# A change to a kernel

A Trainium2 kernel in Tile. Each change is traced through the code before it is run; then its result is given, and at the end why.

## The inputs

From the reference program:

~~~python
D_MODEL = 1024
BATCH = 1
SEQ = 256
DEPTH = 2
HEAD_DIM = 64
MLA_HEADS = 6
MLA_NOPE = 64
MLA_ROPE = 32
MLA_V = 64
MLA_QK = MLA_NOPE + MLA_ROPE
Q_LORA = 256
KV_LORA = 128
SWA_HEADS = 6
SWA_KV_HEADS = 2
SWA_GROUP = SWA_HEADS // SWA_KV_HEADS
WINDOW = 128
SB_HEADS = 4
BLOCK = 128
NUM_BUCKETS = 32
MAX_DISTANCE = 128
D_FF = 2816
ROPE_THETA = 10000.0
EPS = 1e-6
MLA_WIDTH = MLA_HEADS * MLA_V
SWA_WIDTH = SWA_HEADS * HEAD_DIM
SB_WIDTH = SB_HEADS * HEAD_DIM
D_MIX = MLA_WIDTH + SWA_WIDTH + SB_WIDTH
IN_SIZES = (Q_LORA, KV_LORA, MLA_ROPE,
            SWA_HEADS * HEAD_DIM, SWA_KV_HEADS * HEAD_DIM, SWA_KV_HEADS * HEAD_DIM,
            3 * SB_HEADS * HEAD_DIM)
D_IN = Q_LORA + KV_LORA + MLA_ROPE + (SWA_HEADS + 2 * SWA_KV_HEADS) * HEAD_DIM + 3 * SB_HEADS * HEAD_DIM
kernel_name = "hybrid_mla_swa_stickbreak_macaron"
_drawn_inputs = setup_inputs
def setup_inputs(seed: int = 0) -> dict:
    key = jax.random.key(seed)
    ks = jax.random.split(key, 24)
    f32 = jnp.float32
    def nrm(k, shape, scale):
        return jax.random.normal(k, shape, f32) * scale
    def gain(k, shape):
        return 1.0 + 0.1 * jax.random.normal(k, shape, f32)
    x = jax.random.normal(ks[0], (BATCH, SEQ, D_MODEL), f32)
    c = jax.random.normal(ks[1], (BATCH, D_MODEL), f32)
    offset = jax.random.randint(ks[2], (BATCH, 1), 0, 4096, dtype=jnp.int32)
    positions = offset + jnp.arange(SEQ, dtype=jnp.int32)[None, :]
    return {
        "x": x,
        "c": c,
        "positions": positions,
        "rel_bias": nrm(ks[3], (NUM_BUCKETS, SWA_HEADS), 0.5),
        "norm_g": gain(ks[4], (DEPTH, 3, D_MODEL)),
        "w_mod": nrm(ks[5], (DEPTH, D_MODEL, 9 * D_MODEL), 0.5 * D_MODEL ** -0.5),
        "b_mod": nrm(ks[6], (DEPTH, 9 * D_MODEL), 0.02),
        "w_ffn1_gu": nrm(ks[7], (DEPTH, D_MODEL, 2 * D_FF), D_MODEL ** -0.5),
        "w_ffn1_down": nrm(ks[8], (DEPTH, D_FF, D_MODEL), D_FF ** -0.5),
        "w_in": nrm(ks[9], (DEPTH, D_MODEL, D_IN), D_MODEL ** -0.5),
        "q_a_norm": gain(ks[10], (DEPTH, Q_LORA)),
        "kv_a_norm": gain(ks[11], (DEPTH, KV_LORA)),
        "w_uq": nrm(ks[12], (DEPTH, Q_LORA, MLA_HEADS * MLA_QK), Q_LORA ** -0.5),
        "w_ukv": nrm(ks[13], (DEPTH, KV_LORA, MLA_HEADS * (MLA_NOPE + MLA_V)), KV_LORA ** -0.5),
        "mla_q_norm": gain(ks[14], (DEPTH, MLA_QK)),
        "mla_k_norm": gain(ks[15], (DEPTH, MLA_QK)),
        "swa_q_norm": gain(ks[16], (DEPTH, HEAD_DIM)),
        "swa_k_norm": gain(ks[17], (DEPTH, HEAD_DIM)),
        "sinks": nrm(ks[18], (DEPTH, SWA_HEADS), 0.5),
        "out_norm": gain(ks[19], (DEPTH, D_MIX)),
        "w_out": nrm(ks[20], (DEPTH, D_MIX, D_MODEL), D_MIX ** -0.5),
        "w_ffn2_gu": nrm(ks[21], (DEPTH, D_MODEL, 2 * D_FF), D_MODEL ** -0.5),
        "w_ffn2_down": nrm(ks[22], (DEPTH, D_FF, D_MODEL), D_FF ** -0.5),
    }
def setup_inputs(seed=0):
    import zlib
    import numpy as np
    out = dict(_drawn_inputs(seed))
    spreads = {}
    factors = {'q_a_norm': 5.026,
     'mla_q_norm': 5.45,
     'mla_k_norm': 5.632,
     'swa_q_norm': 4.911,
     'swa_k_norm': 5.381,
     'sinks': 34.649}
    for name, (base, spread) in spreads.items():
        noise = np.random.default_rng([zlib.crc32(name.encode()), seed]).standard_normal(out[name].shape)
        drawn = base * np.exp(spread * noise) if base else spread * noise
        out[name] = __import__('jax').numpy.asarray(drawn.astype(out[name].dtype))
    for name, factor in factors.items():
        out[name] = (out[name] * factor).astype(out[name].dtype)
    return out
~~~

## The kernel

This version passes the check below. Parts that the changes do not touch are left out, as marked.

~~~python
from contextlib import ExitStack
import concourse.bass as bass
import concourse.tile as tile
from concourse import mybir
from concourse._compat import with_exitstack
F32 = mybir.dt.float32
F32R = mybir.dt.float32r
BF16 = mybir.dt.bfloat16
I32 = mybir.dt.int32
U8 = mybir.dt.uint8
AF = mybir.ActivationFunctionType
ALU = mybir.AluOpType
AX = mybir.AxisListType
P = 128
T = 256
D = 1024
KD = 8
# ... lines 18 to 27 left out
def split_const(v, parts, bits):
    import math
    out = []
    for _ in range(parts):
# ... lines 32 to 34 left out
        out.append(c)
        v -= c
    return out
def two_pi_parts():
# ... lines 39 to 42 left out
    for _ in range(5):
# ... lines 44 to 46 left out
        out.append(float(c))
        v -= c
    return out
@with_exitstack
def trunk_kernel(ctx: ExitStack, tc: tile.TileContext, x, c, positions, rel_bias, norm_g, w_mod, b_mod,
                 w_ffn1_gu, w_ffn1_down, w_in, q_a_norm, kv_a_norm, w_uq, w_ukv, mla_q_norm, mla_k_norm,
                 swa_q_norm, swa_k_norm, sinks, out_norm, w_out, w_ffn2_gu, w_ffn2_down, consts, out):
    nc = tc.nc
    ACT, DVE, POOL, PE, SP = nc.scalar, nc.vector, nc.gpsimd, nc.tensor, nc.sync
# ... lines 56 to 62 stand in the diff
    ps = ctx.enter_context(tc.tile_pool(name="ps", bufs=4, space=bass.MemoryType.PSUM))
    def pmm():
        return ps.tile([P, 512], F32, tag="mm", name="mm")
    def pacc():
        return ps.tile([P, 512], F32, tag="acc", name="acc")
    cst = const.tile([P, 2 * P + 16], F32, name="cst")
    SP.dma_start(cst, consts)
    ident = cst[:, 0:P]
    tri = cst[:, P:2 * P]
    freqs = cst[:, 2 * P:2 * P + 16]
    x_raw = raw_p.tile([P, 2, D], F32, tag="raw", name="x_raw")
    SP.dma_start(x_raw, x.rearrange("o (b p) d -> p (o b) d", p=P))
    rows = raw_p.tile([P, 3 * P], F32, tag="raw", name="rows")
# ... lines 76 to 101 left out
    nones = const.tile([P, P], F32, name="nones")
    DVE.memset(nones, -1.0)
    ntri = const.tile([P, P], F32, name="ntri")
    DVE.tensor_scalar(ntri, tri, -1.0, None, op0=ALU.mult)
    nhalf = const.tile([P, 16], F32, name="nhalf")
    DVE.memset(nhalf, -0.5)
    ident_b = const.tile([P, P], BF16, name="ident_b")
    DVE.tensor_copy(ident_b, ident)
    mq_b = const.tile([P, P], BF16, name="mq_b")
    DVE.tensor_scalar(mq_b, tri, -1.0, -NEG, op0=ALU.add, op1=ALU.mult)
    mk_b = const.tile([P, P], BF16, name="mk_b")
    DVE.tensor_scalar(mk_b, tri, NEG, None, op0=ALU.mult)
    triT = const.tile([P, P], F32, name="triT")
    tt_ps = pmm()
    PE.transpose(tt_ps[:, 0:P], tri, ident)
    DVE.tensor_copy(triT, tt_ps[:, 0:P])
    ntriT = const.tile([P, P], F32, name="ntriT")
    DVE.tensor_scalar(ntriT, triT, -1.0, 1.0, op0=ALU.mult, op1=ALU.add)
    gtm = const.tile([P, P], U8, name="gtm")
    DVE.tensor_scalar(gtm, tri, 0.5, None, op0=ALU.is_lt)
# ... lines 122 to 126 left out
    for i, r in enumerate((r1, r2, r3)):
        n = (78, 128, 24)[i]
        o = (0, 78, 206)[i]
        cp = pmm()
        PE.transpose(cp[:, 0:n], r[0:n], ident[0:n, 0:n])
        DVE.tensor_copy(cols[:, o:o + n], cp[:, 0:n])
    cond = const.tile([P, 8], F32, name="cond")
    ACT.activation(cond, cols[:, 0:8], AF.Silu)
    c_ng = cols[:, 8:56].rearrange("p (l n r) -> p l n r", l=2, n=3)
    c_on = cols[:, 56:72].rearrange("p (l r) -> p l r", l=2)
    c_qa = cols[:, 72:76].rearrange("p (l r) -> p l r", l=2)
    c_kva = cols[:, 76:78]
    c_bm = cols[:, 78:222].rearrange("p (l v r) -> p l v r", l=2, v=9)
    c_mq = cols[:, 222:224]
    c_mk = cols[:, 224:226]
    c_sq = cols[:, 226:228]
# ... lines 143 to 150 stand in the diff
        ACT.activation(sq, xT[:, d], AF.Square)
        if d:
            DVE.tensor_tensor(ssum, ssum, sq, op=ALU.add)
    for d in range(KD):
        tp = pmm()
        for b in range(2):
            PE.transpose(tp[:, b * P:(b + 1) * P], x_raw[:, b, d * P:(d + 1) * P], ident)
        DVE.tensor_copy(xT[:, d], tp[:, 0:T])
        accum_square(d)
    modc = const.tile([P, 2, 9, 8], F32, name="modc")
    def mod_finish(l, v, m, s, d):
        DVE.tensor_tensor(m, s, c_bm[:, l, v, d], op=ALU.add)
        if v in (1, 4, 7):
            DVE.scalar_tensor_tensor(m, m, 1.0, c_ng[:, l, v // 3, d], op0=ALU.add, op1=ALU.mult)
        elif v in (2, 8):
            DVE.tensor_scalar(m, m, 0.5, None, op0=ALU.mult)
    def mod_accumulate(macc, mr, k):
        if k == 0:
            DVE.tensor_scalar(macc, mr, cond[:, 0:1], None, op0=ALU.mult)
        else:
            DVE.scalar_tensor_tensor(macc, mr, cond[:, k:k + 1], macc, op0=ALU.mult, op1=ALU.add)
    def mod_vec(l, v):
        macc = mod_p.tile([P, D], F32, tag="macc", bufs=1, name="macc")
        for k in range(KD):
            mr = mod_p.tile([P, D], F32, tag="mraw", name="mraw")
            SP.dma_start(mr, w_mod[l, k * P:(k + 1) * P, v * D:(v + 1) * D])
            mod_accumulate(macc, mr, k)
            yield
        mp = pmm()
        for d in range(KD):
            PE.matmul(mp[:, d:d + 1], macc[:, d * P:(d + 1) * P], ones[:, 0:1], start=True, stop=True)
        mod_finish(l, v, modc[:, l, v], mp[:, 0:KD], slice(0, KD))
        yield
    def mod_slices(l, v, d):
        mr = raw_p.tile([P, KD, 2, P], F32, tag="raw", name="mraw2")
        for i in range(2):
            c0 = (v + i) * D + d * P
            SP.dma_start(mr[:, :, i], w_mod[l, :, c0:c0 + P].rearrange("(k p) c -> p k c", p=P))
        macc = wk.tile([P, 2, P], F32, tag="gg", name="macc2")
        for k in range(KD):
            mod_accumulate(macc, mr[:, k], k)
        mp = pacc()
        for i in range(2):
            PE.matmul(mp[:, i:i + 1], macc[:, i], ones[:, 0:1], start=True, stop=True)
        for i in range(2):
            mod_finish(l, v + i, modc[:, l, v + i, d:d + 1], mp[:, i:i + 1], slice(d, d + 1))
    def unit(src, shape, perm=False):
        n = 1
        for e in shape:
            n *= e
        raw = raw_p.tile([P, n], F32, tag="raw", name="raw")
        pat = {2: "p (a b) -> p a b", 3: "p (a b c) -> p a b c"}[len(shape)]
        kw = dict(zip("abc", shape))
        rw = raw.rearrange(pat, **kw)
        if len(shape) == 3:
            for i in range(shape[1]):
# ... lines 207 to 274 stand in the diff
            for u in range(KD // kn):
# ... lines 276 to 283 stand in the diff
                    for a in range(2):
# ... lines 285 to 292 stand in the diff
                f = f0 + t
                if f % 2 == 0:
                    gt[f // 2] = g_p.tile([P, 2, 2, T], F32R, tag="g", name="g")
                g = gt[f // 2][:, f % 2]
                sg = wk.tile([P, T], F32, tag="sg", name="sg")
                ACT.activation(sg, banks[t][:, 0:T], AF.Silu)
                gg = wk.tile([P, T], F32, tag="gg", name="gg")
                DVE.tensor_tensor(gg, sg, banks[t][:, T:2 * T], op=ALU.mult)
                ACT.activation(g[:, 0], gg, AF.Copy)
                DVE.tensor_tensor(g[:, 1], gg, g[:, 0].bitcast(F32), op=ALU.subtract)
        def opening(d):
            mod_slices(0, 0, d)
            t = wk.tile([P, T], F32, tag="sg", name="nt")
            DVE.tensor_scalar(t, xa[:, d], modc[:, 0, 1, d:d + 1], modc[:, 0, 0, d:d + 1], op0=ALU.mult, op1=ALU.add)
            ACT.activation(hh[:, d], t, AF.Copy)
            DVE.tensor_tensor(hl[:, d], t, hh[:, d].bitcast(F32), op=ALU.subtract)
        acc = []
        def dn():
            j = min(gt)
            if not acc:
                acc.extend(pacc() for _ in range(4))
            w = unit(wd[j * 2 * P:(j + 1) * 2 * P].rearrange("(k p) c -> p k c", p=P), (2, D))
            g = gt.pop(j)
# ... lines 316 to 322 stand in the diff
            f0 += G
        for _ in bg:
            pass
        while gt:
            dn()
    bias = const.tile([P, 6, 2, P], F32, name="bias")
    ropet = const.tile([P, 2, 2, 2, 64], F32, name="ropet")
    def rope_tables():
        with tc.tile_pool(name="rt", bufs=1) as rp:
# ... lines 332 to 341 left out
            r = rp.tile(n, F32, name="rr")
            parts = two_pi_parts()
            src = ang
            for _ in range(2):
# ... lines 346 to 349 left out
                DVE.tensor_tensor(kb, kf, ka, op=ALU.subtract)
                for cc in parts:
                    for kk in (ka, kb):
                        DVE.scalar_tensor_tensor(r, kk, -cc, src, op0=ALU.mult, op1=ALU.add)
# ... lines 354 to 356 left out
            cs = rp.tile([P, 2, 2, 16], F32, name="cs")
# ... lines 358 to 371 left out
    def bias_table(bp):
# ... lines 373 to 396 left out
        DVE.tensor_tensor(rel, rel, rl, op=ALU.add)
        dt = bp.tile([P, 16, 6], F32, name="dt")
        DVE.tensor_tensor(dt, tab[:, 1:32:2], tab[:, 0:32:2], op=ALU.subtract)
        relf = rel.rearrange("p b k -> p (b k)")
        yield
        def flat(a):
            return a.rearrange("p h b k -> p h (b k)")
        def select(lo, n, dst):
            if n == 2:
                ind = bp.tile([P, T], F32, tag="ind", bufs=2, name="ind")
                DVE.tensor_scalar(ind, relf, BUCKET_START[lo] - 0.5, None, op0=ALU.is_ge)
                for h in range(6):
                    ACT.activation(flat(dst)[:, h], ind, AF.Identity, bias=tab[:, lo, h:h + 1],
                                   scale=dt[:, lo // 2, h:h + 1])
                yield
                return
            yield from select(lo, n // 2, dst)
            other = bp.tile([P, 6, 2, P], F32, tag=f"lv{n}", name="other")
            yield from select(lo + n // 2, n // 2, other)
            mask = bp.tile([P, T], U8, tag="mask", bufs=2, name="mask")
            DVE.tensor_scalar(mask, relf, BUCKET_START[lo + n // 2 - 1] - 0.5, None, op0=ALU.is_ge)
            for g in range(2):
# ... lines 419 to 421 left out
                yield
        yield from select(0, 32, bias)
        mq = bp.tile([P, P], F32, name="mq")
        DVE.tensor_scalar(mq, tri, -1.0, -NEG, op0=ALU.add, op1=ALU.mult)
        DVE.tensor_tensor(bias[:, :, 0], bias[:, :, 0],
                          mq.rearrange("p (o k) -> p o k", o=1).to_broadcast([P, 6, P]), op=ALU.add)
        yield
    def weave(chains):
        live = [[] for _ in chains]
        while any(chains) or any(live):
            for c, v in zip(chains, live):
                if c and len(v) < 2:
                    v.append(c.pop(0))
                for g in list(v):
# ... lines 436 to 441 stand in the diff
        gv = ap.tile([P, 2, 3], F32, name="gv")
        gr = ap.tile([P, 2, 3], F32, name="gr")
        def heads3(a):
            return a.rearrange("p (h d) -> p h d", h=3)
        def spread(a, n):
            return a.rearrange("p (h o) -> p h o", o=1).to_broadcast([P, a.shape[-1], n])
        def over_heads(a, n):
            return a.rearrange("p (o d) -> p o d", o=1).to_broadcast([P, n, a.shape[-1]])
        def natural(c0, n, nu):
            if 2 * n <= 512:
                bank = pacc()
                banks = [bank[:, 0:n], bank[:, n:2 * n]]
            else:
                banks = [pacc()[:, 0:n] for _ in range(2)]
            shared = 2 * n <= 512
            step = KD // nu
            for u in range(nu):
                wh, wl = unit(wi[:, u * step:(u + 1) * step, c0:c0 + n], (step, n))
                for b in range(2):
# ... lines 461 to 469 stand in the diff
            for u in range(2):
                wh, wl = unit(wi[:, u * 4:(u + 1) * 4, c0:c0 + n * P], (4, n * P), perm)
                for i in range(n):
# ... lines 473 to 479 stand in the diff
            for b in range(2):
                jk = aw.tile([P, 384], F32, tag="pr", name="junk")
                ACT.activation(jk[:, 0:z - a], o_nat[:, b, a:z], AF.Square, accum_out=gss[:, b, gi:gi + 1])
            DVE.tensor_scalar(gv[:, :, gi], gss[:, :, gi], 1.0 / (z - a), EPS, op0=ALU.mult, op1=ALU.add)
            POOL.tensor_tensor(gr[:, :, gi], gv[:, :, gi], nhalf[:, 0:2], op=ALU.pow)
            for b in range(2):
                DVE.tensor_scalar(o_nat[:, b, a:z], o_nat[:, b, a:z], gr[:, b, gi:gi + 1], None, op0=ALU.mult)
            for d in range(a // P, z // P):
                tp = pmm()
                for b in range(2):
                    PE.transpose(tp[:, b * P:(b + 1) * P], o_nat[:, b, d * P:(d + 1) * P], ident)
                g = c_on[:, l, d:d + 1]
# ... lines 492 to 497 stand in the diff
        cT = ap.tile([P, 3, T], F32, tag="s4", name="cT")
        for b in range(2):
            ACT.activation(rawl[:, b], lat[b], AF.Copy)
        for i in range(3):
            tp = pmm()
            for b in range(2):
                PE.transpose(tp[:, b * P:(b + 1) * P], rawl[:, b, i * P:(i + 1) * P], ident)
            g = c_qa[:, l, i:i + 1] if i < 2 else c_kva[:, l:l + 1]
            ACT.activation(cT[:, i], tp[:, 0:T], AF.Copy, scale=g)
        small = raw_p.tile([P, 1920], F32, tag="raw", name="small")
# ... lines 508 to 511 left out
        for b in range(2):
            for i, (a, z) in enumerate(((0, 256), (256, 384), (384, 416))):
                jk = aw.tile([P, 256], F32, tag="pr", name="junk")
                ACT.activation(jk[:, 0:z - a], rawl[:, b, a:z], AF.Square, accum_out=lss[:, i, b:b + 1])
        lv = ap.tile([P, 2, 2], F32, name="lv")
        DVE.tensor_scalar(lv[:, 0], lss[:, 0], 1.0 / 256, EPS, op0=ALU.mult, op1=ALU.add)
        DVE.tensor_scalar(lv[:, 1], lss[:, 1], 1.0 / 128, EPS, op0=ALU.mult, op1=ALU.add)
        lr = ap.tile([P, 2, 2], F32, name="lr")
        POOL.tensor_tensor(lr, lv, nhalf[:, 0:4].rearrange("p (a b) -> p a b", a=2), op=ALU.pow)
        lr2 = ap.tile([P, 2, 2], F32, name="lr2")
        DVE.tensor_tensor(lr2, lr, lr, op=ALU.mult)
        qcat = ap.tile([P, 2, 6, 96], F32, tag="s1", name="qcat")
        kcat = ap.tile([P, 2, 6, 96], F32, tag="s2", name="kcat")
# ... lines 525 to 527 left out
        def rope(dst, src, tb, n, nm):
            ta = aw.tile([P, n, 32], F32, tag="ropa" + nm, name="ropa")
            t2 = aw.tile([P, n, 32], F32, tag="ropb" + nm, name="ropb")
            DVE.tensor_tensor(ta, src, over_heads(tb[:, 0:32], n), op=ALU.mult)
            DVE.tensor_tensor(t2[:, :, 0:16], src[:, :, 16:32], over_heads(tb[:, 32:48], n), op=ALU.mult)
            DVE.tensor_tensor(t2[:, :, 16:32], src[:, :, 0:16], over_heads(tb[:, 48:64], n), op=ALU.mult)
            DVE.tensor_tensor(dst, ta, t2, op=ALU.add)
        for b in range(2):
# ... lines 536 to 545 left out
                sq = aw.tile([P, 3, 64], F32, tag="pr", name="ksq")
# ... lines 547 to 556 left out
            for hf in range(2):
                hs = slice(hf * 3, hf * 3 + 3)
                DVE.tensor_tensor(kcat[:, b, hs, 0:64], kps[hf][:, :, 0:64], spread(rkn[:, hs], 64), op=ALU.mult)
            DVE.tensor_tensor(kcat[:, b, :, 64:96], kr.to_broadcast([P, 6, 32]), spread(rk, 32), op=ALU.mult)
        for b in range(2):
            for hf in range(2):
                hs = slice(hf * 3, hf * 3 + 3)
                qp = pmm()
                for k in range(2):
                    PE.matmul(qp[:, 0:288], cT[:, k, b * P:(b + 1) * P], wuq[:, k, hf * 288:(hf + 1) * 288],
                              start=k == 0, stop=k == 1)
                q3 = heads3(qp[:, 0:288])
                ACT.activation(qcat[:, b, hs, 0:64], q3[:, :, 0:64], AF.Copy)
                rope(qcat[:, b, hs, 64:96], q3[:, :, 64:96], ropet[:, l, 0, b], 3, "q")
                sq = aw.tile([P, 3, 96], F32, tag="pr", name="qsq")
                ACT.activation(sq, q3, AF.Square)
                DVE.tensor_reduce(qss[:, b, hs], sq, axis=AX.X, op=ALU.add)
# ... lines 574 to 576 left out
        DVE.tensor_scalar(qv, qv, EPS, None, op0=ALU.add)
# ... lines 578 to 585 left out
        kT = ap.tile([96, 6, T], F32, name="kT")
        for h2 in range(3):
            for src, dst in ((kcat, kT), (qcat, qT)):
                tp = pmm()
                for i in range(2):
                    for b in range(2):
                        PE.transpose(tp[0:96, (i * 2 + b) * P:(i * 2 + b + 1) * P], src[:, b, h2 * 2 + i], ident)
                o = dst[:, h2 * 2:h2 * 2 + 2].rearrange("p h t -> p (h t)")
                if dst is qT:
# ... lines 595 to 600 stand in the diff
        kss2 = ap.tile([P, 2, 2], F32, name="kss2")
        for b in range(2):
            for h in range(2):
                jk = aw.tile([P, 64], F32, tag="pr", name="junk")
                ACT.activation(jk, ksv[b][:, h * 64:(h + 1) * 64], AF.Square, accum_out=kss2[:, b, h:h + 1])
            ACT.activation(vs[:, b], ksv[b][:, P:2 * P], AF.Copy)
        kv2 = ap.tile([P, 4], F32, name="kv2")
        DVE.tensor_scalar(kv2, kss2.rearrange("p b h -> p (b h)"), 1.0 / 64, EPS, op0=ALU.mult, op1=ALU.add)
        rk2 = ap.tile([P, 4], F32, name="rk2")
        POOL.tensor_tensor(rk2, kv2, nhalf[:, 0:4], op=ALU.pow)
        for b in range(2):
            DVE.tensor_tensor(kn[:, b].rearrange("p (h d) -> p h d", h=2),
                              ksv[b][:, 0:P].rearrange("p (h d) -> p h d", h=2), spread(rk2[:, 2 * b:2 * b + 2], 64),
                              op=ALU.mult)
        tp = pmm()
        for b in range(2):
            PE.transpose(tp[:, b * P:(b + 1) * P], kn[:, b], ident)
        ksT = ap.tile([P, T], F32, name="ksT")
        ACT.activation(ksT, tp[:, 0:T], AF.Copy)
# ... lines 620 to 624 left out
        for i in range(3):
            ACT.activation(sqs[:, i], qps[i], AF.Square)
            ACT.activation(qsT[:, i], qps[i], AF.Copy, scale=gs)
        rp = pmm()
        for b in range(2):
            for i in range(3):
                PE.matmul(rp[:, (b * 3 + i) * 2:(b * 3 + i) * 2 + 2], sqs[:, i, b * P:(b + 1) * P], sel2, start=True,
                          stop=True)
        rv = ap.tile([P, 2, 2, 3], F32, name="rv")
        DVE.tensor_scalar(rv.rearrange("p b s i -> p b i s"),
                          rp[:, 0:12].rearrange("p (b i s) -> p b i s", b=2, i=3), 1.0 / 64, EPS, op0=ALU.mult,
                          op1=ALU.add)
# ... lines 637 to 639 left out
        DVE.tensor_scalar(rqs, rqs, 0.125, None, op0=ALU.mult)
# ... lines 641 to 645 left out
        def mla_group(b, h0, ph):
            nk = (b + 1) * P
            hs = slice(h0, h0 + ph)
            sp = pmm()
# ... lines 650 to 657 left out
            pr = aw.tile([P, 512], F32, tag="pr", name="pr")
# ... lines 659 to 668 left out
            pT = aw.tile([P, 512], F32, tag="pT", name="pT")
# ... lines 670 to 685 left out
        def swa_group(b, s):
            rr = slice(s * 64, (s + 1) * 64)
            hs = slice(s * 3, s * 3 + 3)
            sb = aw.tile([P, 3, P], F32, tag="sb", name="sb")
            for kb in ((b - 1, b) if b else (b,)):
                sp = pmm()
# ... lines 692 to 695 left out
                if kb != b:
                    sc = dst = aw.tile([P, 3, P], F32, tag="pU", name="sc")
# ... lines 698 to 701 left out
            if b:
                DVE.copy_predicated(sb, over_heads(gtm, 3), sc)
            yield
            DVE.tensor_reduce(smx[:, b, hs], sb, axis=AX.X, op=ALU.max)
            DVE.tensor_tensor(smx[:, b, hs], smx[:, b, hs], sink[:, l, hs], op=ALU.max)
            DVE.tensor_scalar(snm[:, b, hs], smx[:, b, hs], -1.0, None, op0=ALU.mult)
            DVE.tensor_tensor(esk[:, b, hs], sink[:, l, hs], smx[:, b, hs], op=ALU.subtract)
            pr = aw.tile([P, 512], F32, tag="pr", name="pr")
            for i in range(3):
                h = s * 3 + i
                ACT.activation(pr[:, i * P:(i + 1) * P], sb[:, i], AF.Exp, bias=snm[:, b, h:h + 1],
                               accum_out=ssm[:, b, h:h + 1])
            ACT.activation(esk[:, b, hs], esk[:, b, hs], AF.Exp)
            DVE.tensor_tensor(ssm[:, b, hs], ssm[:, b, hs], esk[:, b, hs], op=ALU.add)
            DVE.reciprocal(srs[:, b, hs], ssm[:, b, hs])
            yield
            tp = pmm()
            for i in range(3):
                PE.transpose(tp[:, i * P:(i + 1) * P], pr[:, i * P:(i + 1) * P], ident)
            tp3 = tp[:, 0:384].rearrange("p (i k) -> p i k", i=3)
            pT = aw.tile([P, 512], F32, tag="pT", name="pT")
            pT3 = pT[:, 0:384].rearrange("p (i k) -> p i k", i=3)
            if b:
                DVE.tensor_tensor(pT3, tp3, over_heads(triT, 3), op=ALU.mult)
                pU = aw.tile([P, 3, P], F32, tag="pU", name="pU")
                DVE.tensor_tensor(pU, tp3, over_heads(ntriT, 3), op=ALU.mult)
            else:
                ACT.activation(pT[:, 0:384], tp[:, 0:384], AF.Copy)
            yield
            opv = pmm()
            for i in range(3):
                o = opv[:, i * 64:(i + 1) * 64]
                PE.matmul(o, pT3[:, i], vs[:, b, rr], start=True, stop=b == 0)
                if b:
                    PE.matmul(o, pU[:, i], vs[:, 0, rr], start=False, stop=True)
            DVE.tensor_tensor(heads3(o_nat[:, b, 384 + s * 192:384 + (s + 1) * 192]), heads3(opv[:, 0:192]),
                              spread(srs[:, b, hs], 64), op=ALU.mult)
# ... lines 739 to 805 stand in the diff
    def every(it, n):
        it = (1 for _ in it)
        while True:
            for _ in range(n):
# ... lines 810 to 816 stand in the diff
    ap = aw = None
    for l in range(DEPTH):
        if l == 0:
            with tc.tile_pool(name="bt", bufs=1) as bp:
                ffn(l, 0, w_ffn1_gu[l], w_ffn1_down[l], (l, 1),
                    every(chain(mod_vec(l, 4), mod_vec(l, 3), mod_vec(l, 2), bias_table(bp)), 10))
# ... lines 823 to 837 stand in the diff
    ov = out.rearrange("o (b p) d -> p (o b) d", p=P)
    for b in range(2):
        ot = raw_p.tile([P, D], F32, tag="raw", name="ot")
        for hf in range(2):
            tp = pmm()
            for j in range(4):
                PE.transpose(tp[:, j * P:(j + 1) * P], xT[:, hf * 4 + j, b * P:(b + 1) * P], ident)
            if hf:
                ACT.activation(ot[:, hf * 512:(hf + 1) * 512], tp, AF.Copy)
# ... lines 847 to 859 left out
def kernel(**inputs):
# ... lines 861 to 868 left out
    for name, a in ins:
        arrays[f"in_{name}_dram"] = a
        args.append(nc.dram_tensor(f"in_{name}_dram", a.shape, _mybir.dt.from_np(a.dtype), kind="ExternalInput").ap())
    for i, (shape, dtype) in enumerate(_OUTS):
        dt = _mybir.dt.from_np(_np.dtype(dtype))
        args.append(nc.dram_tensor(f"out_{i}_dram", shape, dt, kind="ExternalOutput").ap())
# ... lines 875 to 879 left out
~~~

## The check

Each version is built for the chip and then run in the instruction-level simulator with its race detector on. The run must end, and the outputs must be finite and agree with the reference within bounds. A version can fail by a data race, a semaphore race, a deadlock, NaN or inf, wrong values, a read of memory that it has not written, or a refusal by the build. The simulator fills memory that was never written with NaN and refuses most reads of bytes that still belong to an earlier tile. Tile gives a tile its slot at its first write; tiles of one tag take their slots in the order in which the code first writes them, while other ready work may be reordered; a deadlock over slots is found when the kernel is built.

## Change 1, to the kernel above

~~~diff
--- before.py
+++ after.py
@@ -56,7 +56,7 @@
     const = ctx.enter_context(tc.tile_pool(name="const", bufs=1))
     res = ctx.enter_context(tc.tile_pool(name="res", bufs=1))
     raw_p = ctx.enter_context(tc.tile_pool(name="raw", bufs=4))
-    hl_p = ctx.enter_context(tc.tile_pool(name="hl", bufs=3))
+    hl_p = ctx.enter_context(tc.tile_pool(name="hl", bufs=5))
     mod_p = ctx.enter_context(tc.tile_pool(name="mod", bufs=2))
     wk = ctx.enter_context(tc.tile_pool(name="wk", bufs=2))
     g_p = ctx.enter_context(tc.tile_pool(name="g", bufs=3))
@@ -143,8 +143,9 @@
     c_sk = cols[:, 228:230]
     xT = res.tile([P, KD, T], F32, name="xT")
     xa = res.tile([P, KD, T], F32, name="xa")
-    hh = res.tile([P, KD, T], F32R, name="hh")
-    hl = res.tile([P, KD, T], F32R, name="hl")
+    h_hi = res.tile([P, KD, T + 2], F32R, name="h_hi")
+    h_lo = res.tile([P, KD, T + 2], F32R, name="h_lo")
+    hh, hl = h_hi[:, :, 0:T], h_lo[:, :, 0:T]
     ssum = res.tile([P, T], F32, name="ssum")
     def accum_square(d):
         sq = ssum if d == 0 else wk.tile([P, T], F32, tag="sq", name="sq")
@@ -207,68 +208,116 @@
                 SP.dma_start(rw[:, :, i], src[:, :, i])
         else:
             SP.dma_start(rw, src)
-        hi = hl_p.tile([P, n], F32R, tag="hi", name="hi")
-        lo = hl_p.tile([P, n], F32R, tag="lo", name="lo")
-        if perm:
-            rv = raw.rearrange("p (k s i d) -> p s k i d", s=2, i=3, d=64)
-            hv = hi.rearrange("p (k i s d) -> p s k i d", s=2, i=3, d=64)
-            lv = lo.rearrange("p (k i s d) -> p s k i d", s=2, i=3, d=64)
-            for s in range(2):
-                ACT.activation(hv[:, s], rv[:, s], AF.Copy)
-                DVE.tensor_tensor(lv[:, s], rv[:, s], hv[:, s].bitcast(F32), op=ALU.subtract)
-        else:
-            ACT.activation(hi, raw, AF.Copy)
-            DVE.tensor_tensor(lo, raw, hi.bitcast(F32), op=ALU.subtract)
-        return hi.rearrange(pat, **kw), lo.rearrange(pat, **kw)
+        his, los = [], []
+        kw["a"] = shape[0] // 2
+        for i in range(2):
+            hi = hl_p.tile([P, n // 2], F32R, tag="hi", name="hi")
+            lo = hl_p.tile([P, n // 2], F32R, tag="lo", name="lo")
+            r = raw[:, i * n // 2:(i + 1) * n // 2]
+            if perm:
+                rv = r.rearrange("p (k s i d) -> p s k i d", s=2, i=3, d=64)
+                hv = hi.rearrange("p (k i s d) -> p s k i d", s=2, i=3, d=64)
+                lv = lo.rearrange("p (k i s d) -> p s k i d", s=2, i=3, d=64)
+                for s in range(2):
+                    ACT.activation(hv[:, s], rv[:, s], AF.Copy)
+                    DVE.tensor_tensor(lv[:, s], rv[:, s], hv[:, s].bitcast(F32), op=ALU.subtract)
+            else:
+                ACT.activation(hi, r, AF.Copy)
+                DVE.tensor_tensor(lo, r, hi.bitcast(F32), op=ALU.subtract)
+            for k in range(shape[0] // 2):
+                his.append(hi.rearrange(pat, **kw)[:, k])
+                los.append(lo.rearrange(pat, **kw)[:, k])
+        return his, los
     def mm3(o, wh, wl, ah, al, start, stop):
         PE.matmul(o, wh, ah, start=start, stop=False)
         PE.matmul(o, wh, al, start=False, stop=False)
         PE.matmul(o, wl, ah, start=False, stop=stop)
     def scale_x(l, n, d):
         DVE.tensor_scalar(xa[:, d], xT[:, d], modc[:, l, 3 * n + 1, d:d + 1], None, op0=ALU.mult)
-    def token_scale():
-        sp = pmm()
+    def token_scale(bank):
+        sp = bank()
         for b in range(2):
             PE.matmul(sp[:, b:b + 1], ssum[:, b * P:(b + 1) * P], ones[:, 0:1], start=True, stop=True)
         v = wk.tile([P, 2], F32, tag="nv", name="nv")
         DVE.tensor_scalar(v, sp[:, 0:2], 1.0 / D, EPS, op0=ALU.mult, op1=ALU.add)
         r = wk.tile([P, 2], F32, tag="nr", name="nr")
         POOL.tensor_tensor(r, v, nhalf[:, 0:2], op=ALU.pow)
-        rb = pmm()
+        rb = bank()
         for b in range(2):
             PE.matmul(rb[:, b * P:(b + 1) * P], r[:, b:b + 1].to_broadcast([P, P]), ident, start=True, stop=True)
         return rb[:, 0:T]
-    def norm(l, n):
-        rb = token_scale()
+    def shifts(l, n):
+        sh = modc[:, l, 3 * n]
+        ACT.activation(h_hi[:, :, T], sh, AF.Copy)
+        DVE.tensor_tensor(h_lo[:, :, T], sh, h_hi[:, :, T].bitcast(F32), op=ALU.subtract)
+        ACT.activation(h_hi[:, :, T + 1], sh, AF.Copy)
+        DVE.tensor_tensor(h_lo[:, :, T + 1], sh, h_hi[:, :, T + 1].bitcast(F32), op=ALU.subtract)
+    def unscaled(d):
+        ACT.activation(hh[:, d], xa[:, d], AF.Copy)
+        DVE.tensor_tensor(hl[:, d], xa[:, d], hh[:, d].bitcast(F32), op=ALU.subtract)
+    def norm(l, n, rb):
         for d in range(KD):
             t = wk.tile([P, T], F32, tag="sg", name="nt")
             sh = modc[:, l, 3 * n, d:d + 1]
             DVE.tensor_tensor(t, xa[:, d], rb, op=ALU.mult)
             ACT.activation(hh[:, d], t, AF.Identity, bias=sh)
             DVE.scalar_tensor_tensor(hl[:, d], t, sh, hh[:, d].bitcast(F32), op0=ALU.add, op1=ALU.subtract)
-    def residual(l, v, d, psum, nxt):
+    def residual(l, v, d, psum, nxt, late):
         DVE.scalar_tensor_tensor(xT[:, d], psum, modc[:, l, v, d:d + 1], xT[:, d], op0=ALU.mult, op1=ALU.add)
         if nxt is not None:
+            scale_x(nxt[0], nxt[1], d)
+            if d not in late:
+                unscaled(d)
             accum_square(d)
-            scale_x(nxt[0], nxt[1], d)
-    def down(acc, w, first, last, ah, al, l, v, nxt):
+    def down(acc, w, first, last, ah, al, l, v, nxt, late=()):
         wh, wl = w
         order = [(d, i) for d in range(KD) for i in range(2)] if last else [(d, i) for i in range(2) for d in range(KD)]
         for d, i in order:
             o = acc[d // 2][:, (d % 2) * T:(d % 2 + 1) * T]
             cs = slice(d * P, (d + 1) * P)
-            mm3(o, wh[:, i, cs], wl[:, i, cs], ah(i), al(i), first and i == 0 and d % 2 == 0,
+            mm3(o, wh[i][:, cs], wl[i][:, cs], ah(i), al(i), first and i == 0 and d % 2 == 0,
                 last and i == 1 and d % 2 == 1)
             if last and i == 1 and d % 2 == 1:
                 for e in (d - 1, d):
-                    residual(l, v, e, acc[e // 2][:, (e % 2) * T:(e % 2 + 1) * T], nxt)
+                    residual(l, v, e, acc[e // 2][:, (e % 2) * T:(e % 2 + 1) * T], nxt, late)
+        for d in late if last else ():
+            unscaled(d)
     def ffn(l, n, wgu, wd, nxt, bg):
         gu = wgu.rearrange("(k p) (a c) -> p k a c", p=P, a=2)
         start = l == 0 and n == 0
-        groups = [6 if start else 4]
+        groups = [6] if start else []
         while sum(groups) < NFF:
             groups.append(2)
         gt = {}
+        def up_unscaled(f0):
+            banks = [[pmm() for _ in range(2)] for _ in range(2)]
+            for u in range(2):
+                w = unit(gu[:, u * 4:(u + 1) * 4, :, f0 * P:(f0 + 2) * P], (4, 2, 2 * P))
+                for k in range(4):
+                    kk = u * 4 + k
+                    for t in range(2):
+                        cs = slice(t * P, (t + 1) * P)
+                        for a in range(2):
+                            mm3(banks[t][a][:, 0:T + 2], w[0][k][:, a, cs], w[1][k][:, a, cs], h_hi[:, kk], h_lo[:, kk],
+                                kk == 0, kk == 7)
+            rb = token_scale(pacc)
+            rsb = wk.tile([P, T], F32, tag="rsb", bufs=1, name="rsb")
+            ACT.activation(rsb, rb, AF.Copy)
+            norm(l, n, rsb)
+            gt[f0 // 2] = g_p.tile([P, 2, 2, T], F32R, tag="g", name="g")
+            for t in range(2):
+                g = gt[f0 // 2][:, t]
+                sc = wk.tile([P, 2], F32, tag="shc", name="shc")
+                for a in range(2):
+                    ACT.activation(sc[:, a:a + 1], banks[t][a][:, T:T + 1], AF.Copy)
+                sg = wk.tile([P, T], F32, tag="sg", name="sg")
+                DVE.tensor_tensor(sg, banks[t][0][:, 0:T], rsb, op=ALU.mult)
+                ACT.activation(sg, sg, AF.Silu, bias=sc[:, 0:1])
+                gg = wk.tile([P, T], F32, tag="gg", name="gg")
+                DVE.tensor_tensor(gg, banks[t][1][:, 0:T], rsb, op=ALU.mult)
+                DVE.scalar_tensor_tensor(gg, gg, sc[:, 1:2], sg, op0=ALU.add, op1=ALU.mult)
+                ACT.activation(g[:, 0], gg, AF.Copy)
+                DVE.tensor_tensor(g[:, 1], gg, g[:, 0].bitcast(F32), op=ALU.subtract)
         def up(f0, G):
             banks = [pmm() if t < 4 else pacc() for t in range(G)]
             kn = 8 // G
@@ -276,8 +325,7 @@
                 if start and G == 6:
                     opening(u)
                 if kn == 1:
-                    w = [a.rearrange("p (k a) c -> p k a c", k=1)
-                         for a in unit(gu[:, u, :, f0 * P:(f0 + G) * P], (2, G * P))]
+                    w = unit(gu[:, u, :, f0 * P:(f0 + G) * P], (2, G * P))
                 else:
                     w = unit(gu[:, u * kn:(u + 1) * kn, :, f0 * P:(f0 + G) * P], (kn, 2, G * P))
                 for t in range(G):
@@ -285,8 +333,8 @@
                         for k in range(kn):
                             kk = u * kn + k
                             cs = slice(t * P, (t + 1) * P)
-                            mm3(banks[t][:, a * T:(a + 1) * T], w[0][:, k, a, cs], w[1][:, k, a, cs], hh[:, kk],
-                                hl[:, kk], kk == 0 and a == 0, kk == 7 and a == 1)
+                            wv = [v[a][:, cs] if kn == 1 else v[k][:, a, cs] for v in w]
+                            mm3(banks[t][:, a * T:(a + 1) * T], wv[0], wv[1], hh[:, kk], hl[:, kk], kk == 0 and a == 0, kk == 7 and a == 1)
             while len(gt) > 2:
                 dn()
             for t in range(G):
@@ -316,7 +364,10 @@
             down(acc, w, j == 0, j == NFF // 2 - 1, lambda i: g[:, i, 0], lambda i: g[:, i, 1], l, 3 * n + 2, nxt)
         f0 = 0
         for G in groups:
-            up(f0, G)
+            if f0 == 0 and not start:
+                up_unscaled(f0)
+            else:
+                up(f0, G)
             next(bg, None)
             while gt and 2 * (min(gt) + 1) <= f0:
                 dn()
@@ -436,6 +487,9 @@
                     if next(g, 0) == 0:
                         v.remove(g)
     def attention(l, ap, aw, bg):
+        def step(n):
+            for _ in range(n):
+                next(bg, None)
         wi = w_in[l].rearrange("(k p) c -> p k c", p=P)
         o_nat = xa.rearrange("p k t -> p (k t)").rearrange("p (b d) -> p b d", b=2)
         gss = ap.tile([P, 2, 3], F32, name="gss")
@@ -461,9 +515,28 @@
                     for k in range(step):
                         kk = u * step + k
                         ts = slice(b * P, (b + 1) * P)
-                        mm3(banks[b], hh[:, kk, ts], hl[:, kk, ts], wh[:, k], wl[:, k],
+                        mm3(banks[b], hh[:, kk, ts], hl[:, kk, ts], wh[k], wl[k],
                             kk == 0 and not (shared and b), kk == 7 and not (shared and not b))
             return banks
+        def unscaled_keys(c0):
+            banks = [pacc() for _ in range(4)]
+            for u in range(2):
+                wh, wl = unit(wi[:, u * 4:(u + 1) * 4, c0:c0 + 4 * P], (4, 4 * P))
+                for k in range(4):
+                    kk = u * 4 + k
+                    for i in range(4):
+                        cs = slice(i * P, (i + 1) * P)
+                        mm3(banks[i][:, 0:T + 2], wh[k][:, cs], wl[k][:, cs], h_hi[:, kk], h_lo[:, kk], kk == 0, kk == 7)
+            rb = token_scale(pmm)
+            rsb = wk.tile([P, T], F32, tag="rsb", bufs=1, name="rsb")
+            ACT.activation(rsb, rb, AF.Copy)
+            norm(l, 1, rsb)
+            for i in range(4):
+                sc = wk.tile([P, 2], F32, tag="shc", name="shc")
+                ACT.activation(sc, banks[i][:, T:T + 2], AF.Copy, scale=0.125 if i < 2 else 1.0)
+                t = wk.tile([P, T], F32, tag="sg", name="ct")
+                DVE.tensor_tensor(t, banks[i][:, 0:T], rsb, op=ALU.mult)
+                ACT.activation(cqk[:, i], t, AF.Identity, scale=0.125 if i < 2 else 1.0, bias=sc[:, 0:1])
         def transposed(c0, n, perm):
             banks = [pacc() for _ in range((n + 1) // 2)]
             outs = [banks[i // 2][:, (i % 2) * T:(i % 2 + 1) * T] for i in range(n)]
@@ -473,7 +546,7 @@
                     for k in range(4):
                         kk = u * 4 + k
                         cs = slice(i * P, (i + 1) * P)
-                        mm3(outs[i], wh[:, k, cs], wl[:, k, cs], hh[:, kk], hl[:, kk], kk == 0 and i % 2 == 0,
+                        mm3(outs[i], wh[k][:, cs], wl[k][:, cs], hh[:, kk], hl[:, kk], kk == 0 and i % 2 == 0,
                             kk == 7 and (i % 2 == 1 or i == n - 1))
             return outs
         def group_norm(gi, a, z):
@@ -492,6 +565,9 @@
                 ACT.activation(hh[:, d], tp[:, 0:T], AF.Copy, scale=g)
                 DVE.scalar_tensor_tensor(hl[:, d], tp[:, 0:T], g, hh[:, d].bitcast(F32), op0=ALU.mult,
                                          op1=ALU.subtract)
+        cqk = ap.tile([P, 4, T], F32, name="cqk")
+        unscaled_keys(1056)
+        step(5)
         lat = natural(0, 416, 2)
         rawl = ap.tile([P, 2, 416], F32, tag="s3", name="rawl")
         lss = ap.tile([P, 3, 2], F32, name="lss")
@@ -595,6 +671,56 @@
                     ACT.activation(o, tp[0:96], AF.Copy, scale=gq[0:96])
                 else:
                     DVE.tensor_copy(o, tp[0:96])
+        cv = natural(1568, 256, 1)
+        vc = ap.tile([P, 2, T], F32, name="vc")
+        for b in range(2):
+            ACT.activation(vc[:, b], cv[b], AF.Copy)
+        def stick_group(par):
+            rr = slice(par * 64, (par + 1) * 64)
+            def scores(z, k0, n, closed):
+                for i in range(2):
+                    PE.matmul(z[:, i * n:(i + 1) * n], cqk[rr, 2 + i, k0:k0 + P], cqk[rr, i, k0:T], start=i == 0,
+                              stop=False)
+                for i in range(2):
+                    PE.matmul(z[:, i * n:i * n + P], ident_b, mk_b, start=False, stop=closed and i == 1)
+            sps = []
+            for k0, n, t1, t2 in ((P, P, "sb", "pU"), (0, T, "pr", "pT")):
+                z = pmm()
+                scores(z, k0, n, True)
+                zz = aw.tile([P, 2 * n], F32, tag=t1, name="zz")
+                sp = aw.tile([P, 2 * n], F32, tag=t2, name="spt")
+                ACT.activation(zz, z[:, 0:2 * n], AF.Abs)
+                ACT.activation(zz, zz, AF.Exp, scale=-1.0)
+                ACT.activation(zz, zz, AF.Ln, bias=1.0)
+                DVE.scalar_tensor_tensor(sp, z[:, 0:2 * n], 0.0, zz, op0=ALU.max, op1=ALU.add)
+                sps.append((zz, sp))
+            yield
+            for j, (k0, n) in enumerate(((P, P), (0, T))):
+                z = pmm()
+                scores(z, k0, n, False)
+                if j:
+                    for i in range(2):
+                        PE.matmul(z[:, i * T + P:(i + 1) * T], nones, sps[0][1][:, i * P:(i + 1) * P], start=False,
+                                  stop=False)
+                PE.matmul(z[:, 0:2 * n], ntri, sps[j][1], start=False, stop=True)
+                ACT.activation(sps[j][0], z[:, 0:2 * n], AF.Exp)
+            a1, a0 = sps[0][0], sps[1][0]
+            yield
+            opc = pmm()
+            for i in range(2):
+                h = par + 2 * i
+                hd = slice(h * 64, (h + 1) * 64)
+                o0 = opc[:, i * 64:(i + 1) * 64]
+                o1 = opc[:, P + i * 64:P + (i + 1) * 64]
+                PE.matmul(o0, a0[:, i * T:i * T + P], vc[:, 0, hd], start=True, stop=True)
+                PE.matmul(o1, a0[:, i * T + P:(i + 1) * T], vc[:, 0, hd], start=True, stop=False)
+                PE.matmul(o1, a1[:, i * P:(i + 1) * P], vc[:, 1, hd], start=False, stop=True)
+            for b in range(2):
+                ACT.activation(o_nat[:, b, 768:1024].rearrange("p (i q d) -> p q i d", i=2, q=2)[:, par],
+                               opc[:, b * P:(b + 1) * P].rearrange("p (i d) -> p i d", i=2), AF.Copy)
+            yield
+        weave([[stick_group(0)], [stick_group(1)]])
+        step(8)
         ksv = natural(800, 256, 1)
         kn = aw.tile([P, 2, P], F32, tag="pU", name="kn")
         vs = ap.tile([P, 2, P], F32, name="vs")
@@ -739,67 +865,17 @@
             yield
         mla = [mla_group(0, 0, 3), mla_group(0, 3, 3), mla_group(1, 0, 2), mla_group(1, 2, 2), mla_group(1, 4, 2)]
         swa = [swa_group(b, s) for b in range(2) for s in range(2)]
+        step(8)
         weave([mla, swa])
-        cps = transposed(1056, 4, False)
-        cqk = ap.tile([P, 4, T], F32, tag="s1", name="cqk")
-        for i in range(4):
-            ACT.activation(cqk[:, i], cps[i], AF.Copy, scale=0.125 if i < 2 else 1.0)
-        cv = natural(1568, 256, 1)
-        vc = ap.tile([P, 2, T], F32, tag="s2", name="vc")
-        for b in range(2):
-            ACT.activation(vc[:, b], cv[b], AF.Copy)
+        step(9)
+        group_norm(2, 768, 1024)
         group_norm(0, 0, 384)
         group_norm(1, 384, 768)
-        def stick_group(par):
-            rr = slice(par * 64, (par + 1) * 64)
-            def scores(z, k0, n, closed):
-                for i in range(2):
-                    PE.matmul(z[:, i * n:(i + 1) * n], cqk[rr, 2 + i, k0:k0 + P], cqk[rr, i, k0:T], start=i == 0,
-                              stop=False)
-                for i in range(2):
-                    PE.matmul(z[:, i * n:i * n + P], ident_b, mk_b, start=False, stop=closed and i == 1)
-            sps = []
-            for k0, n, t1, t2 in ((P, P, "sb", "pU"), (0, T, "pr", "pT")):
-                z = pmm()
-                scores(z, k0, n, True)
-                zz = aw.tile([P, 2 * n], F32, tag=t1, name="zz")
-                sp = aw.tile([P, 2 * n], F32, tag=t2, name="spt")
-                ACT.activation(zz, z[:, 0:2 * n], AF.Abs)
-                ACT.activation(zz, zz, AF.Exp, scale=-1.0)
-                ACT.activation(zz, zz, AF.Ln, bias=1.0)
-                DVE.scalar_tensor_tensor(sp, z[:, 0:2 * n], 0.0, zz, op0=ALU.max, op1=ALU.add)
-                sps.append((zz, sp))
-            yield
-            for j, (k0, n) in enumerate(((P, P), (0, T))):
-                z = pmm()
-                scores(z, k0, n, False)
-                if j:
-                    for i in range(2):
-                        PE.matmul(z[:, i * T + P:(i + 1) * T], nones, sps[0][1][:, i * P:(i + 1) * P], start=False,
-                                  stop=False)
-                PE.matmul(z[:, 0:2 * n], ntri, sps[j][1], start=False, stop=True)
-                ACT.activation(sps[j][0], z[:, 0:2 * n], AF.Exp)
-            a1, a0 = sps[0][0], sps[1][0]
-            yield
-            opc = pmm()
-            for i in range(2):
-                h = par + 2 * i
-                hd = slice(h * 64, (h + 1) * 64)
-                o0 = opc[:, i * 64:(i + 1) * 64]
-                o1 = opc[:, P + i * 64:P + (i + 1) * 64]
-                PE.matmul(o0, a0[:, i * T:i * T + P], vc[:, 0, hd], start=True, stop=True)
-                PE.matmul(o1, a0[:, i * T + P:(i + 1) * T], vc[:, 0, hd], start=True, stop=False)
-                PE.matmul(o1, a1[:, i * P:(i + 1) * P], vc[:, 1, hd], start=False, stop=True)
-            for b in range(2):
-                ACT.activation(o_nat[:, b, 768:1024].rearrange("p (i q d) -> p q i d", i=2, q=2)[:, par],
-                               opc[:, b * P:(b + 1) * P].rearrange("p (i d) -> p i d", i=2), AF.Copy)
-            yield
-        weave([[stick_group(0)], [stick_group(1)]])
-        group_norm(2, 768, 1024)
         acc = [pacc() for _ in range(4)]
-        for j in range(4):
+        for n, j in enumerate((3, 0, 1, 2)):
             w = unit(w_out[l, j * 2 * P:(j + 1) * 2 * P].rearrange("(k p) c -> p k c", p=P), (2, D))
-            down(acc, w, j == 0, j == 3, lambda i: hh[:, 2 * j + i], lambda i: hl[:, 2 * j + i], l, 5, (l, 2))
+            down(acc, w, n == 0, n == 3, lambda i: hh[:, 2 * j + i], lambda i: hl[:, 2 * j + i], l, 5, (l, 2),
+                 (2 * j, 2 * j + 1))
     def chain(*its):
         for it in its:
             yield from it
@@ -810,7 +886,7 @@
                 if next(it, 0) == 0:
                     return
             yield
-    rb0 = token_scale()
+    rb0 = token_scale(pmm)
     for d in range(KD):
         DVE.tensor_tensor(xa[:, d], xT[:, d], rb0, op=ALU.mult)
     rope_tables()
@@ -823,15 +899,11 @@
             ap = ctx.enter_context(tc.tile_pool(name="ap", bufs=1))
             aw = ctx.enter_context(tc.tile_pool(name="aw", bufs=2))
         else:
-            norm(l, 0)
+            shifts(l, 0)
             ffn(l, 0, w_ffn1_gu[l], w_ffn1_down[l], (l, 1), every(chain(*(mod_vec(l, v) for v in (5, 7, 6, 8))), 5))
-        norm(l, 1)
-        if l == 0:
-            for v in (5, 7, 6):
-                for _ in mod_vec(l, v):
-                    pass
-        attention(l, ap, aw, None)
-        norm(l, 2)
+        shifts(l, 1)
+        attention(l, ap, aw, chain(*(mod_vec(l, v) for v in (5, 7, 6))) if l == 0 else iter(()))
+        shifts(l, 2)
         last = l + 1 == DEPTH
         ffn(l, 2, w_ffn2_gu[l], w_ffn2_down[l], None if last else (l + 1, 0),
             iter(()) if last else every(chain(mod_vec(l, 8), *(mod_vec(l + 1, v) for v in (1, 0, 4, 3, 2))), 6))
~~~

### Trace

**Step 1. Hunks in order.**
- Pools: `hl_p` goes from 3 to 5 bufs.
- Residents: `hh`/`hl` become views of columns 0:T of `h_hi`/`h_lo`, `[P, 8, 258]` F32R.
- `unit` yields two half tiles per tag (`hi`, `lo`) and returns lists of k rows.
- `token_scale(bank)`, `shifts`, `unscaled` and `norm(l, n, rb)`: the PSUM tag becomes a parameter; columns T and T+1 hold the shift.
- `residual`/`down` gain `late`; the operands of `down` index lists.
- `ffn`: groups of 2 outside the opening; `up_unscaled` is new; `up` indexes lists.
- `attention`: `step`, `unscaled_keys`, list indexing; `cqk`/`vc` lose tags s1/s2; stick-breaking moves before SWA; the j order is 3, 0, 1, 2.
- Main loop: `norm` calls become `shifts`; a `mod_vec` chain is passed to attention.

**Step 2. Space.** The largest `unit` has n = 2048: (4,2,256), (2,1024), (8,256), (4,512). Before, `hl` took 2 tags × 3 × 8192 = 49152 bytes per partition. Now it takes 2 × 5 × 4096 = 40960, which frees 8192. Additions are `h_hi`/`h_lo` 2 × 64 = 128, `rsb` 1024, `shc` at most 64 with padding, `cqk` 4096 and `vc` 2048, together 7360. Tags s1 and s2 keep `qcat`/`kcat` at 4608 each, so nothing is gained there. The net is 832 bytes less, and the phase without `ap` shrinks more. PSUM stays at 4 + 4 banks.

**Step 3. `unit` halves.** For (4,2,256): n//2 = 1024, `kw["a"] = 2`, and `rw` was formed earlier with a = 4. i = 0 takes raw 0:1024 (k 0, 1), i = 1 takes 1024:2048 (k 2, 3), so the list is in k order. For (2,768) in the opening, a = 1, and each list entry is the gate or up half; `v[a][:, cs] if kn == 1` picks it correctly. For perm (4,384), each half has 768 columns, so k resolves to 2 in `"p (k s i d)"`, and both s passes fill the half. A unit holds two slots of five per tag, and its matmuls follow before the next unit but one. No slot wait cycles.

**Step 4. Does the extended operand hold written data?** `h_hi[:, kk]` is read over 258 columns in `up_unscaled` and `unscaled_keys` only. Columns T and T+1 are written by `shifts`, called before each of those: `shifts(l, 0)` for l = 1, `shifts(l, 1)`, and `shifts(l, 2)`. Columns 0:T come from `unscaled(d)`. The opening `up` reads `hh` alone. Both shift columns are written as F32R by ACT and DVE, like the rest. A width of 258 is under 512, and 258 fp32 fit one 2 KiB bank.

**Step 5. Are the modulation vectors ready?** `shifts(0,1)` needs vector 3, and `scale_x` in the first ffn needs 4; both are in that ffn's `bg`, drained by `for _ in bg` before the final `dn`. In attention for l = 0, the chain 5, 7, 6 has 3 × 9 = 27 yields. The steps make 5 + 8 + 8 + 9 = 30 calls, so the 27th finishes vector 6. All precede `down` (5, then 7 in `scale_x`) and `shifts(0,2)` (6). `natural` has its own local `step = KD // nu`, which does not hide the outer function elsewhere. For l = 1, vectors 5, 7, 6, 8 are drained in ffn1; vectors 1, 0, 4, 3, 2 are drained in layer 0's ffn2. Each is written before its read.

**Step 6. Algebra of `up_unscaled`.** The bank holds W·(x·scale) in 0:T and W·shift in T. `rsb` varies along tokens, the free axis, and is the same on every partition, so multiplying after the matmul is valid. Gate: `Silu(bank*rsb + sc0)`. Up: `(bank*rsb + sc1)*sg`. Both match the norm form. In `unscaled_keys`, q rows use scale 0.125 on both `t` and `sc`; k rows use 1.0. Each DVE operation has one PSUM input, as the Trainium skill's PSUM page requires (a second would be read as zeros).

**Step 7. Slots of PSUM.** `up_unscaled` holds four `mm` banks, so a `pmm()` inside would hang. `token_scale(pacc)` draws from `acc` instead, whose earlier four are released by residual reads already issued. `unscaled_keys` does the reverse: four `acc` held, `token_scale(pmm)`. `natural(0, 416, 2)` then needs two `acc` banks, freed once `cqk` is written. `mod_vec` takes one `mm` at points where no `mm` group is open. The crossing of tags is exactly what avoids a cycle.

**Step 8. `late` at attention's end.** j runs 3, 0, 1, 2. `group_norm(2)` writes hh[6], hh[7]; groups 0 and 1 write 0 to 5. The last pass, j = 2, reads hh[4] and hh[5] for every d, with d outermost. After d = 1 the residual runs for 0 and 1 and `unscaled` overwrites hh[0], hh[1], whose matmuls were in an earlier pass. At d = 5, without `late`, hh[4] would be overwritten while d = 6 still needs it. `late` is `(4, 5)`, and `for d in late if last else ()` rewrites them after the loop. `start` goes with n == 0, and the lambdas are called while j is current.

**Step 9. `xa` against `o_nat`.** Stick output goes to `o_nat[:, b, 768:1024]`, that is xa[:, 3] and xa[:, 7]. The last earlier read of these is `norm(l, 1, rsb)` in `unscaled_keys`, traced before; Tile orders the overwrite. `scale_x` rewrites xa only after all three `group_norm` calls. `ssum` is read in `token_scale` and next rewritten in a later last `down`.

**Step 10. The moved stick block.** The two groups together take two each of sb, pU, pr, pT, with `aw` at 2 bufs. Sizes 256 and 512 fit tags already at 384 or 512. At most two `mm` per group are written before their ACT and DVE readers follow. `kn` takes pU after the weave. `natural(1568, 256, 1)` reads `hh` after `norm` and before any `group_norm`. Nothing collides.

**Step 11. ffn groups.** Outside the opening there are 11 groups of 2. At f0 = 0 `gt` is empty, then holds gt[0]; at f0 = 2, `2*(0+1) <= 2` runs `dn` on it. At the end, f0 = 20 leaves gt[10] for the final loop, so the last `down` with j = 10 still follows the `bg` drain. Three `g` slots suffice.

**Step 12. Weighing.** No place leads to a failure. The riskiest new access is the overwrite of `hh` during attention's last `down`, closed by `if d not in late:` with `(2 * j, 2 * j + 1)`; next is the 258-column operand, closed by `shifts`. Residual doubt lies in the unseen lines and the builder's handling of the strided F32R bitcast, on which the Trainium skill does not say. The forecast is a pass.

Verdict before the run: it passes the check (chance of passing: 88 in 100).

### Result

The version passed the check.

## Why change 1 passed

A near version deadlocked:

~~~text
DeadlockException: Deadlock detected!
Tile mm_4700 (needed by I-4701, InstMatmult from kernel.py::240) is waiting for a slot of tag 'mm' (without tag= or offset=, a tile's tag is its name) of pool 'ps' (bufs=4); all of that tag's slots are held by mm_4578, mm_4579, mm_4580, mm_4581.
Tile hi_4956 (needed by I-4958, InstActivation from kernel.py::225) is waiting for a slot of tag 'hi' (without tag= or offset=, a tile's tag is its name) of pool 'hl' (bufs=5); all of that tag's slots are held by hi_4791, hi_4795, hi_4850, hi_4854, hi_4952.
[cut]
~~~

From that version to this one (the hunks that bear on the fault; 5 others are left out):

~~~diff
--- before.py
+++ after.py
@@ -235,6 +235,6 @@
     def scale_x(l, n, d):
         DVE.tensor_scalar(xa[:, d], xT[:, d], modc[:, l, 3 * n + 1, d:d + 1], None, op0=ALU.mult)
-    def token_scale():
-        sp = pmm()
+    def token_scale(bank):
+        sp = bank()
         for b in range(2):
             PE.matmul(sp[:, b:b + 1], ssum[:, b * P:(b + 1) * P], ones[:, 0:1], start=True, stop=True)
@@ -243,5 +243,5 @@
         r = wk.tile([P, 2], F32, tag="nr", name="nr")
         POOL.tensor_tensor(r, v, nhalf[:, 0:2], op=ALU.pow)
-        rb = pmm()
+        rb = bank()
         for b in range(2):
             PE.matmul(rb[:, b * P:(b + 1) * P], r[:, b:b + 1].to_broadcast([P, P]), ident, start=True, stop=True)
@@ -298,5 +301,5 @@
                             mm3(banks[t][a][:, 0:T + 2], w[0][k][:, a, cs], w[1][k][:, a, cs], h_hi[:, kk], h_lo[:, kk],
                                 kk == 0, kk == 7)
-            rb = token_scale()
+            rb = token_scale(pacc)
             rsb = wk.tile([P, T], F32, tag="rsb", bufs=1, name="rsb")
             ACT.activation(rsb, rb, AF.Copy)
~~~

The easiest place to break was `up_unscaled`. It opens `banks = [[pmm() for _ in range(2)] for _ in range(2)]`, which takes all four slots of tag `mm` (`bufs=4`). These banks can be released only after `rsb` exists, because `DVE.tensor_tensor(sg, banks[t][0][:, 0:T], rsb, op=ALU.mult)` and the matching `gg` product of `banks[t][1]` need it. `rsb` comes from `token_scale`, which itself needs PSUM tiles.

In the near version `token_scale()` drew `sp = pmm()`, a fifth `mm` tile. Its first writer is the matmul into `sp`, which matches the message: mm_4700, needed by I-4701, an InstMatmult, waits while mm_4578 to mm_4581 hold every slot. The first hunk's numbering puts line 240 at that matmul, and in the printed code `up_unscaled` is the only caller of `token_scale` that holds four `mm` tiles, so these four consecutive tiles are its `banks`. The `hi` wait is likely a consequence, since later `unit` calls queue behind.

In this version `rb = token_scale(pacc)` puts both `sp` and `rb` in tag `acc`. No `acc` tile is pending there: the preceding `down` has issued its residual reads, and this ffn's own `acc` is made only in a later `dn`.

The deciding rule is in the message: a first write waits for a slot of its tag. The count of four against five comes from the code. The near version failed while building, so nothing reached a chip.

The trace in hindsight. Step 7 decided it: four `mm` banks held, so a `pmm()` inside "would hang", and `token_scale(pacc)` avoids this. The near run shows exactly that hang.

Two side statements are false. Step 4 says "The opening `up` reads `hh` alone"; `mm3` there also takes `hl[:, kk]`. Step 6 says "Each DVE operation has one PSUM input"; the final `g[:, 1]` subtraction has none, so the true count is at most one.

Recounted and right: 832 bytes saved, 27 yields against 30 calls, 11 groups, `xa[:, 3]` and `xa[:, 7]`. The doubt in step 12 about the strided F32R bitcast is settled for the build and simulator only; a chip was not run.

To carry over. When PSUM tiles are held across a helper call that produces what their readers need, count the slots of the helper's tag as well: four held of `bufs=4` leaves none, so a helper called there cannot draw from that tag; here it draws from `acc`.
